# Five-stage transformer forward pass with split-precision streamed weights

A Trainium2 kernel in Tile, and a series of changes to it. Each change is traced through the code, then its result is given.

The kernel keeps a residual `x` of 16 feature tiles by 256 tokens on chip and runs five stages over it: `even`, `odd`, `mix`, `cross` and `ffn`. Weights stream from HBM in the order of the flat list `plan` into a ring of `raw` tiles; ScalarE rounds each half-block to a float32r `hi` tile and VectorE forms the remainder `lo`. `mtile` and `wide` take weight units strictly by the counter `self.uo` and accumulate hi and lo products in PSUM. Evacuations and side work are Python generators that `sub` advances between matmuls, so the place where each one yields decides the order in which instructions are issued. Semaphores follow from tracked tile accesses, and slots of a tag pass from tile to tile in the order of first writes.

## The inputs

The reference program's inputs, by name, type and shape:

~~~text
x: float32 [1, 256, 2048]
even_norm: float32 [1, 2048]
even_w_in: float32 [1, 2048, 7168]
even_b_glu: float32 [1, 2048]
even_w_dw: float32 [1, 31, 1024]
even_b_dw: float32 [1, 1024]
even_conv_ln_g: float32 [1, 1024]
even_conv_ln_b: float32 [1, 1024]
even_w_pw: float32 [1, 1024, 1024]
even_b_pw: float32 [1, 1024]
even_w_out: float32 [1, 2048, 2048]
odd_norm: float32 [1, 2048]
odd_w_in: float32 [1, 2048, 2896]
odd_q_norm: float32 [1, 512]
odd_w_qb: float32 [1, 512, 2048]
odd_kv_norm: float32 [1, 256]
odd_w_uk: float32 [1, 16, 128, 256]
odd_w_uv: float32 [1, 16, 256, 128]
odd_w_iq: float32 [1, 512, 1024]
odd_ik_ln_g: float32 [1, 64]
odd_ik_ln_b: float32 [1, 64]
odd_w_out: float32 [1, 2048, 2048]
final_norm: float32 [2048]
mem_2: float32 [1, 256, 2048]
mix_norm_2: float32 [1, 2048]
w_mix_in_2: float32 [1, 2048, 7184]
gdn_conv_2: float32 [1, 4, 3072]
gdn_a_log_2: float32 [1, 8]
gdn_dt_bias_2: float32 [1, 8]
gdn_out_norm_2: float32 [1, 128]
sc_conv_2: float32 [1, 3, 1024]
w_mix_out_2: float32 [1, 2048, 2048]
xattn_norm_2: float32 [1, 2048]
mem_norm_2: float32 [1, 2048]
w_xq_2: float32 [1, 2048, 2048]
w_xk_2: float32 [1, 2048, 2048]
w_xv_2: float32 [1, 2048, 2048]
w_xo_2: float32 [1, 2048, 2048]
ffn_norm_2: float32 [1, 2048]
w_ffn_up_2: float32 [1, 2048, 11264]
ffn_conv_2: float32 [1, 3, 11264]
w_ffn_down_2: float32 [1, 5632, 2048]
final_norm_2: float32 [2048]
~~~

## The kernel

This version passes the check below. Parts that the changes do not touch are left out, as marked.

~~~python
from collections import deque
from contextlib import ExitStack
import numpy as np
import concourse.bass as bass
from concourse import mybir
F32 = mybir.dt.float32
F32R = mybir.dt.float32r
AF = mybir.ActivationFunctionType
OP = mybir.AluOpType
AX = mybir.AxisListType
P = 128
T = 256
EPS = 1e-6
NEG = -1e30
LOW = -1e38
TAKEN = -3e38
UNITS = 16
VEC = [
    ("even_norm", 16), ("b_glu", 16), ("b_dw", 8), ("ln_g", 8), ("ln_b", 8), ("b_pw", 8), ("w_dw", 248),
    ("odd_norm", 16), ("q_norm", 4), ("kv_norm", 2), ("ik_g", 1), ("ik_b", 1), ("final_norm", 16),
    ("mix_norm", 16), ("gdn_conv", 96), ("out_norm", 1), ("sc_conv", 24), ("a_log", 8), ("dt_bias", 8),
    ("xattn_norm", 16), ("mem_norm", 16), ("ffn_norm", 16), ("ffn_conv", 264), ("final_norm_2", 16),
]
VOFF = {}
# ... lines 25 to 28 left out
NVEC = _o
def masks():
# ... lines 31 to 35 left out
    utri = ((row <= col) & same(64)).astype(np.float64)
    blk = same(64).astype(np.float64)
    mincl = np.where((row <= col) & same(64), 0.0, NEG)
    low = []
    for b in (1, 2, 4, 8, 16, 32):
        low.append((same(2 * b) & ((row // b) % 2 == 1) & ((col // b) % 2 == 0)).astype(np.float64))
    c0 = np.concatenate([np.eye(P), causal384], 1).astype(np.float32)
    c1 = np.concatenate([utri, blk, mincl, low[0].T] + low, 1).astype(np.float32)
    return c0, c1
def units(w):
    k, m = w.shape
    return w.reshape(k // P, P, m // P, P).transpose(2, 0, 1, 3).reshape(-1, P, P)
def pack(u, n=UNITS):
    return np.ascontiguousarray(u.reshape(-1, n, P, P).transpose(0, 2, 1, 3).reshape(-1, P, n * P))
def pack_wide(w, nk):
    k, m = w.shape
    return np.ascontiguousarray(
        w.reshape(k // (P * nk), nk, P, m // 512, 512).transpose(3, 0, 2, 1, 4).reshape(-1, P, nk * 512))
def cols(v):
    return v.reshape(-1, P).T
def feature_major(a):
    return np.ascontiguousarray(a.T.reshape(-1, P, a.shape[0]).transpose(1, 0, 2))
def layout(i):
    even_in = i["even_w_in"][0]
    odd_in = i["odd_w_in"][0]
    odd_in = np.concatenate([odd_in[:, :848], np.zeros((2048, 48), np.float32), odd_in[:, 848:]], 1)
    mix_in = i["w_mix_in_2"][0]
    mix_in = np.concatenate(
        [mix_in[:, :4096], mix_in[:, 4112:], mix_in[:, 4096:4112], np.zeros((2048, 112), np.float32)], 1)
    def late_first(w):
        return np.concatenate([w[1024:], w[:1024]], 0)
    qb = units(i["odd_w_qb"][0]).reshape(8, 2, 4, P, P)
    uk = np.stack([units(i["odd_w_uk"][0, h].T) for h in range(16)]).reshape(8, 2, 2, P, P)
# ... lines 69 to 78 left out
        "ik_b": np.concatenate([i["odd_ik_ln_b"][0]] * 2)[:, None],
        "final_norm": cols(i["final_norm"]), "mix_norm": cols(i["mix_norm_2"][0]),
        "gdn_conv": taps(i["gdn_conv_2"][0]), "out_norm": cols(i["gdn_out_norm_2"][0]),
        "sc_conv": taps(i["sc_conv_2"][0]),
        "a_log": np.broadcast_to(i["gdn_a_log_2"][0], (P, 8)),
        "dt_bias": np.broadcast_to(i["gdn_dt_bias_2"][0], (P, 8)),
        "xattn_norm": cols(i["xattn_norm_2"][0]), "mem_norm": cols(i["mem_norm_2"][0]),
        "ffn_norm": cols(i["ffn_norm_2"][0]), "ffn_conv": taps(i["ffn_conv_2"][0]),
        "final_norm_2": cols(i["final_norm_2"]),
    }
    c0, c1 = masks()
    return {
        "x": feature_major(i["x"][0]), "mem": feature_major(i["mem_2"][0]),
        "vec": np.ascontiguousarray(np.concatenate([v[n] for n, _ in VEC], 1)),
        "c0": c0, "c1": c1,
        "even_in": pack(units(np.concatenate([even_in[:, :5120], even_in[:, 6144:]], 1))),
        "even_v": pack_wide(even_in[:, 5120:6144], 4), "even_pw": pack(units(i["even_w_pw"][0])),
        "even_out": pack(units(late_first(i["even_w_out"][0]))),
        "odd_in": pack(units(odd_in)), "odd_iq": pack(units(i["odd_w_iq"][0])),
        "odd_heads": pack(heads.reshape(-1, P, P)), "odd_out": pack(units(i["odd_w_out"][0])),
        "mix_in": pack(units(mix_in)), "mix_out": pack(units(late_first(i["w_mix_out_2"][0]))),
        "xq": pack(units(i["w_xq_2"][0])), "xk": pack(units(i["w_xk_2"][0])), "xv": pack_wide(i["w_xv_2"][0], 4),
        "xo": pack(units(i["w_xo_2"][0])), "up": pack(units(i["w_ffn_up_2"][0])),
        "down": pack(down.reshape(-1, P, P)),
    }
class XT:
    def __init__(self, ap):
        self.ap, self.done = ap, set()
class Program:
    AHEAD = 3
    RAW = 5
    CONV = 1.6
    def __init__(self, nc, tc, ctx, d, out):
        self.nc, self.tc, self.ctx, self.d, self.out = nc, tc, ctx, d, out
        pool = lambda name, bufs=1, **k: ctx.enter_context(tc.tile_pool(name=name, bufs=bufs, **k))
        self.const = pool("const")
        self.ring = pool("ring")
        self.big = pool("big")
        self.tmp = pool("tmp")
        self.psum = pool("psum", space=bass.MemoryType.PSUM)
        self.tasks, self.bg, self.credit, self.rate = [], deque(), 0.0, 0
        self.evs, self.r_ok = [], True
        self.plan, self.half, self.high = [], [], []
        self.raws, self.loaded = {}, 0
        self.uo = 0
        self.n = 0
    def name(self, s):
        self.n += 1
        return f"{s}_{self.n}"
    def t(self, pool, tag, shape, bufs=1, dt=F32):
        return pool.tile(list(shape), dt, tag=tag, name=self.name(tag), bufs=bufs)
    def ps(self, tag="sd", bufs=4):
        return self.psum.tile([P, 512], F32, tag=tag, name=self.name(tag), bufs=bufs)
    def v(self, name, i=0, n=1):
        o, _ = VOFF[name]
        return self.vec[:, o + i:o + i + n]
    def load(self):
        if self.loaded < 2 * len(self.plan):
            b, h = divmod(self.loaded, 2)
            name, b = self.plan[b]
            r = self.t(self.ring, "raw", (P, 1024), bufs=self.RAW)
            self.nc.sync.dma_start(r, self.d[name][b][:, h * 1024:(h + 1) * 1024])
            self.raws[self.loaded] = r
            self.loaded += 1
    def split_hi(self):
        hi = self.t(self.ring, "hi", (P, 1024), bufs=self.AHEAD + 2, dt=F32R)
        self.nc.scalar.activation(hi, self.raws[len(self.high)], AF.Copy)
        self.high.append(hi)
    def split(self):
        n = len(self.half)
        if len(self.high) == n:
            self.split_hi()
        lo = self.t(self.ring, "lo", (P, 1024), bufs=self.AHEAD + 1, dt=F32R)
        self.nc.vector.tensor_sub(lo, self.raws.pop(n), self.high[n].bitcast(F32))
        self.half.append((self.high[n], lo))
        self.load()
    def unit(self, width=1):
        n, o = divmod(self.uo, 8)
        last = 2 * len(self.plan)
        while len(self.half) < min(n + 1 + self.AHEAD, last):
            self.split()
        if o >= 4 and len(self.high) < min(n + 2 + self.AHEAD, last):
            self.split_hi()
        self.uo += width
        hi, lo = self.half[n]
        if n:
            self.half[n - 1] = self.high[n - 1] = None
        s = slice(o * P, (o + width) * P)
        return hi[:, s], lo[:, s]
    def sub(self):
        for e in list(self.evs):
            if (self.r_ok or not e[1]) and next(e[0], True):
                self.evs.remove(e)
        self.credit = self.credit + self.rate if self.bg else 0.0
        while self.bg and self.credit >= 1:
            self.credit -= 1
            g = self.bg.popleft()
            if next(g, True) is None:
                self.bg.insert(min(1, len(self.bg)), g)
        for g in list(self.tasks):
            if next(g, True):
                self.tasks.remove(g)
    def until(self, ready):
        while not ready():
            self.sub()
    def mtile(self, xt, nk, ev, r=False):
        mm = self.nc.tensor.matmul
        ps = self.ps("mm", 3)
        for i in range(nk):
            self.until(lambda: i in xt.done)
            hi, lo = self.unit()
            x = xt.ap[:, i, :]
            if i == 0:
                mm(ps, hi, x, start=True, stop=False)
                mm(ps[:, :T], lo, x[:, :T], start=False, stop=False)
            else:
                mm(ps[:, :T], lo, x[:, :T], start=False, stop=False)
                mm(ps, hi, x, start=False, stop=i == nk - 1)
            if i % 4 == 3 and i < nk - 1:
                self.sub()
        self.evs.append((ev(ps), r))
        self.sub()
    def wide(self, xt, nk, width, n0=0):
# ... lines 202 to 204 left out
        for k in range(nk):
            self.until(lambda: k in xt.done)
            hi, lo = self.unit(width)
            for t in range(2):
                a, b = (xt.ap[:, k, o + t * P:o + (t + 1) * P] for o in (0, T))
                mm(ps[t][:, :n], a, hi, start=k == 0, stop=False)
                mm(ps[t][:, :n], b, hi, start=False, stop=False)
                mm(ps[t][:, :n], a, lo, start=False, stop=k == nk - 1)
            self.sub()
        return ps
    def merge(self, ps, out=None, r=False):
        nc = self.nc
        t = self.t(self.tmp, "eva", (P, T), 3)
        nc.scalar.activation(t, ps[:, T:], AF.Copy)
        yield
        y = self.t(self.tmp, "evb", (P, T), 3) if out is None else out
        if r:
            nc.vector.tensor_add(t, ps[:, :T], t)
            nc.vector.tensor_mul(y, t, self.r)
        else:
            nc.vector.tensor_add(y, ps[:, :T], t)
        return y
    def hilo(self, xt, k, y):
        h = xt.ap[:, k, :T]
        self.nc.scalar.activation(h, y, AF.Copy)
        yield
        self.nc.vector.tensor_sub(xt.ap[:, k, T:], y, h.bitcast(F32))
        xt.done.add(k)
    def bcast_row(self, out, col, t, rhs=None):
        self.nc.tensor.matmul(out[:, t * P:(t + 1) * P], col.to_broadcast([P, P]),
                              self.ident if rhs is None else rhs, start=True, stop=True)
    def col_sums(self, out, c0, tiles):
        for t in range(2):
            for j, a in enumerate(tiles):
                self.nc.tensor.matmul(out[:, c0 + t:c0 + t + 1], a[:, t * P:(t + 1) * P], self.ones,
                                      start=j == 0, stop=j == len(tiles) - 1)
    def power(self, out, a):
        self.nc.gpsimd.tensor_tensor(out=out, in0=a, in1=self.mhalf[:, :a.shape[-1]], op=OP.pow)
    def start_norm(self, n=1):
        self.acc = [self.t(self.tmp, f"acc{j}", (P, T), 1) for j in range(n)]
        self.summed = 0
    def fin_x(self, m, ps, xt, gain, scales=(None,)):
# ... lines 247 to 266 left out
    def rsqrt_mean(self, out, ps, n):
        self.nc.vector.tensor_scalar(out, ps, 1.0 / n, EPS, op0=OP.mult, op1=OP.add)
        self.power(out, out)
    def make_r(self):
# ... lines 271 to 281 left out
        for t in range(2):
            self.bcast_row(ps, c[:, 2 + t:3 + t], t)
        self.r = self.t(self.tmp, "r", (P, T), 2)
        nc.scalar.activation(self.r, ps[:, :T], AF.Copy)
        self.r_ok = True
    def make_r2(self):
        nc = self.nc
        self.r_ok = False
        while self.summed < 16:
            yield
        ps = self.ps()
        self.col_sums(ps, 0, self.acc[:1])
        self.col_sums(ps, 2, self.acc[1:])
        c = self.t(self.tmp, "rc", (P, 8), 3)
        nc.vector.tensor_copy(c[:, 6:8], ps[:, 2:4])
        self.rsqrt_mean(c[:, 2:4], ps[:, 0:2], 2048)
# ... lines 298 to 307 left out
        for t in range(2):
            self.bcast_row(ps, c[:, 2 + t:3 + t], 2 + t)
        self.r = self.t(self.tmp, "r", (P, T), 2)
        r1 = self.t(self.tmp, "r", (P, T), 2)
        nc.scalar.activation(self.r, ps[:, :T], AF.Copy)
        nc.scalar.activation(r1, ps[:, T:], AF.Copy)
        self.r_ok = True
        for m in range(16):
# ... lines 316 to 318 left out
    def attn_head(self, pool, qt, kt, vt, mask, scales, done):
# ... lines 320 to 325 left out
        c = self.t(pool, "sc", (P, 8), 2)
        halves = (slice(0, P), slice(P, 384))
        for t, h in enumerate(halves):
            nc.vector.scalar_tensor_tensor(s[:, h], ps[:, h], scales[t], mask[:, h], op0=OP.mult, op1=OP.add)
        for t, h in enumerate(halves):
            nc.vector.tensor_reduce(c[:, t:t + 1], s[:, h], axis=AX.X, op=OP.max, negate=True)
        yield
        for t, h in enumerate(halves):
            nc.scalar.activation(s[:, h], s[:, h], AF.Exp, bias=c[:, t:t + 1], accum_out=c[:, 2 + t:3 + t])
        yield
        nc.vector.reciprocal(c[:, 4:6], c[:, 2:4])
        for t, h in enumerate(halves):
            nc.vector.tensor_scalar(s[:, h], s[:, h], c[:, 4 + t:5 + t], None, op0=OP.mult)
        yield
        ps = self.ps()
        for j in range(3):
            nc.tensor.transpose(ps[:, j * P:(j + 1) * P], s[:, j * P:(j + 1) * P], self.ident)
        pt = self.t(pool, "pt", (P, 384), 2)
        nc.scalar.activation(pt, ps[:, :384], AF.Copy)
        yield
        ps = self.ps()
        mm(ps[:, :T], vt[0], pt[:, :T], start=True, stop=False)
        mm(ps[:, P:T], vt[1], pt[:, T:], start=False, stop=True)
        yield from done(ps)
    def setup(self):
        nc = self.nc
        self.x = self.big.tile([P, 16, T], F32, tag="x", name="x")
        self.vec = self.const.tile([P, NVEC], F32, name="vec")
        c0 = self.const.tile([P, 512], F32, name="c0")
        self.ident, self.causal = c0[:, :P], c0[:, P:]
        self.ones = self.const.tile([P, 1], F32, name="ones")
        self.mhalf = self.const.tile([P, 8], F32, name="mhalf")
        nc.gpsimd.memset(self.ones, 1.0)
        nc.gpsimd.memset(self.mhalf, -0.5)
        nc.sync.dma_start(self.vec, self.d["vec"])
        nc.scalar.dma_start(self.x[:, 0:4, :], self.d["x"][:, 0:4, :])
        self.load()
        for j in range(1, 4):
            nc.scalar.dma_start(self.x[:, 4 * j:4 * j + 4, :], self.d["x"][:, 4 * j:4 * j + 4, :])
        self.load()
        self.load()
        nc.sync.dma_start(c0, self.d["c0"])
        while self.loaded < self.RAW:
            self.load()
    def new_xt(self, pool=None, tag="xt", n=16, bufs=2):
        return XT(self.t(pool or self.big, tag, (P, n, 2 * T), bufs, F32R))
    def first_xt(self):
        nc = self.nc
        xt = self.new_xt()
        self.start_norm()
        sq = [self.t(self.tmp, f"sq{j}", (P, T), 1) for j in range(1)]
        for j in range(4):
            for m in range(4 * j, 4 * j + 4):
                g = self.v("even_norm", m)
                nc.scalar.activation(xt.ap[:, m, :T], self.x[:, m, :], AF.Copy, scale=g)
                nc.vector.scalar_tensor_tensor(xt.ap[:, m, T:], self.x[:, m, :], g, xt.ap[:, m, :T].bitcast(F32),
                                               op0=OP.mult, op1=OP.subtract)
                xt.done.add(m)
            if j == 0:
                self.split()
                self.split()
        def stats():
            for m in range(16):
                sq = self.acc[0] if m == 0 else self.t(self.tmp, "sq0", (P, T), 1)
                nc.scalar.activation(sq, self.x[:, m, :], AF.Square)
                if m:
                    nc.vector.tensor_add(self.acc[0], self.acc[0], sq)
                self.summed += 1
                if m % 4 == 3:
                    yield
        self.tasks += [stats(), self.make_r()]
        next(self.tasks[1])
        return xt
    def even(self, xt):
        nc = self.nc
        with self.tc.tile_pool(name="even", bufs=1) as pool:
# ... lines 402 to 410 left out
            def conv(i):
                a = y[:, i, :]
                nc.vector.tensor_scalar(a, u[:, i, 0:T], w(i, 0), self.v("b_dw", i), op0=OP.mult, op1=OP.add)
                yield
                for j in range(1, 31):
                    nc.vector.scalar_tensor_tensor(a, u[:, i, j:j + T], w(i, j), a, op0=OP.mult, op1=OP.add)
                    yield
                convs[0] += 1
            sg = {}
            def ev_gt(i, ps):
                z = yield from self.merge(ps, r=True)
                yield
                sg[i] = self.t(pool, "sg", (P, T), 2)
                nc.scalar.activation(sg[i], z, AF.Sigmoid, bias=self.v("b_glu", 8 + i))
            def ev_val(i, ps):
                z = yield from self.merge(ps, r=True)
                nc.vector.scalar_tensor_tensor(u[:, i, 30:], z, self.v("b_glu", i), sg.pop(i), op0=OP.add, op1=OP.mult)
                self.bg.append(conv(i))
            def ev_gate(i, ps):
                z = yield from self.merge(ps, r=True)
                yield
                nc.scalar.activation(sga[:, i, :], z, AF.Silu)
            xp = XT(None)
            normed = []
            def ln():
                while convs[0] < 8:
                    yield
                yield
# ... lines 439 to 446 left out
                for j in range(4):
                    a = y[:, 2 * j:2 * j + 2, :]
                    nc.vector.tensor_sub(a, a, ps[:, None, :T].to_broadcast([P, 2, T]))
                sq = self.t(pool, "u", (P, 8, T))
                for j in range(4):
                    yield
                    nc.scalar.activation(sq[:, 2 * j:2 * j + 2, :], y[:, 2 * j:2 * j + 2, :], AF.Square)
                yield
                ps = self.ps()
                self.col_sums(ps, 0, [sq[:, i, :] for i in range(8)])
                self.rsqrt_mean(c[:, 4:6], ps[:, 0:2], 1024)
                yield
# ... lines 459 to 480 left out
            def ev_q(h, ps):
                hd[h, "q"] = yield from self.merge(ps, out=self.t(pool, "q", (P, T), 2))
            def ev_k(h, ps):
                hd[h, "k"] = yield from self.merge(ps, out=self.t(pool, "k", (P, T), 2), r=True)
            def ev_bg(h, ps):
                z = yield from self.merge(ps, r=True)
                yield
                g = self.t(pool, "sgb", (P, T), 2)
                nc.scalar.activation(g, z, AF.Silu)
                self.tasks.append(head(h, g))
            def head(h, g):
                q, k = (hd.pop((h, w)) for w in ("q", "k"))
                def done(ps):
                    o = self.t(pool, "oh", (P, T), 1)
                    nc.vector.tensor_mul(o, ps[:, :T], g)
                    yield
                    yield from self.hilo(yt, h, o)
                vt = [val[:, t, h * P:(h + 1) * P] for t in range(2)]
                yield from self.attn_head(pool, q, k, vt, self.causal, rs, done)
            def ev_pw(i, ps):
                z = yield from self.merge(ps)
                nc.vector.scalar_tensor_tensor(z, z, self.v("b_pw", i), sga[:, i, :], op0=OP.add, op1=OP.mult)
                yield
                yield from self.hilo(yt, 8 + i, z)
# ... lines 505 to 528 left out
    def odd(self, xt):
        nc = self.nc
        mm = nc.tensor.matmul
        with self.tc.tile_pool(name="odd", bufs=1) as pool:
# ... lines 533 to 542 left out
            ok = set()
            def norm(src, n, dst, gain, acc):
                for j in range(n):
                    sq = acc if j == 0 else self.t(self.tmp, "sq0", (P, T), 1)
# ... lines 547 to 565 left out
            def ev_cq(m, ps):
                yield from self.merge(ps, out=cq[m], r=True)
                if m == 3:
                    self.tasks.append(norm(cq, 4, cqx, "q_norm", self.t(pool, "s", (P, T), 2)))
            def ev_ckv(m, ps):
                yield from self.merge(ps, out=ckv[m], r=True)
                if m == 1:
                    self.tasks.append(norm(ckv, 2, ckx, "kv_norm", self.t(pool, "s", (P, T), 2)))
            def ev_ik(ps):
                z = yield from self.merge(ps, out=self.t(pool, "pt", (P, T), 2), r=True)
                self.tasks.append(ik_norm(z))
# ... lines 577 to 608 left out
            def ev_gate(h, ps):
                z = yield from self.merge(ps, r=True)
                yield
                sg[h] = self.t(pool, "sg", (P, T), 12)
                nc.scalar.activation(sg[h], z, AF.Silu)
            def gates(*hs):
                for h in hs:
                    self.mtile(xt, 16, lambda ps: ev_gate(h, ps), True)
            scored = [0]
            def ev_iq(j, ps):
                z = yield from self.merge(ps, out=self.t(pool, "q", (P, T), 3))
                self.tasks.append(index(j, z))
# ... lines 621 to 640 left out
            def topk():
                c = self.t(pool, "top", (P, 16))
                nc.vector.scalar_tensor_tensor(score, self.causal, LOW / NEG, score, op0=OP.mult, op1=OP.add)
                for _ in range(8):
                    for s, o in ((slice(0, P), 0), (slice(P, 384), 8)):
                        nc.vector.max(out=c[:, o:o + 8], in_=score[:, s])
                        nc.vector.match_replace(out=score[:, s], in_to_replace=c[:, o:o + 8], in_values=score[:, s],
                                                imm_value=TAKEN)
                    yield
                nc.vector.tensor_scalar(mask, score, 2 * LOW, NEG, op0=OP.is_gt, op1=OP.mult)
                nc.vector.tensor_add(mask, mask, self.causal)
                ok.add("mask")
            hd = {}
            def ev_q(h, w, ps):
                hd[h, w] = yield from self.merge(ps, out=self.t(pool, w, (P, T), 3))
            def head(h, e, v):
                for _ in range(2 + 2 * e):
                    yield
                q, k = hd.pop((h, "q")), hd.pop((h, "k"))
                def done(ps):
                    o = self.t(pool, "oh", (P, T), 2)
                    nc.vector.tensor_mul(o, ps[:, :T], sg.pop(h))
                    yield
                    yield from self.hilo(yt, h, o)
                vs = [v[:, t, e * P:(e + 1) * P] for t in range(2)]
                yield from self.attn_head(pool, q, k, vs, mask, (128.0 ** -0.5,) * 2, done)
# ... lines 667 to 692 left out
    def mix(self, xt):
        nc = self.nc
        mm = nc.tensor.matmul
        with self.tc.tile_pool(name="mix", bufs=1) as pool:
# ... lines 697 to 709 left out
            def ev_ba(ps):
                z = yield from self.merge(ps, out=self.t(pool, "og", (P, T)), r=True)
                self.tasks.append(gates(z))
# ... lines 713 to 747 left out
            def causal_conv(z, w, n, y):
                nc.scalar.activation(y, z[:, 3:], AF.Copy, scale=w(n - 1))
                yield
                for j in range(n - 2, -1, -1):
                    o = 3 - (n - 1 - j)
                    nc.vector.scalar_tensor_tensor(y, z[:, o:o + T], w(j), y, op0=OP.mult, op1=OP.add)
            self.nz = 0
            def padded():
                self.nz += 1
                return zp[self.nz % 3]
# ... lines 758 to 770 left out
            def ev_z(h, ps):
                z = yield from self.merge(ps, r=True)
                yield
                g = self.t(pool, "sz", (P, T), 3)
                nc.scalar.activation(g, z, AF.Silu)
                state[h][2] = g
            free = {"solve": True, "scan": True}
            def take(what):
                while not free[what]:
                    yield
                free[what] = False
            def head(h):
# ... lines 783 to 845 left out
                def level(lv):
                    al = self.t(pool, "al", (P, T), 2)
                    nc.vector.tensor_mul(tri(al), tri(a), both(low[lv]))
                    return al
# ... lines 850 to 884 left out
                for n in range(4):
# ... lines 886 to 891 left out
                    if n:
                        mm(pv[rows, :P], wn[:, cs], st, start=False, stop=True)
                    nc.scalar.activation(vn[rows, s], pv[rows, :P], AF.Copy)
                    yield
                    if n < 3:
# ... lines 897 to 901 left out
                    if n < 3:
                        new = self.t(pool, "st", (P, P), 2)
                        if n:
                            nc.vector.scalar_tensor_tensor(new, st, egr[:, n * 64 + 63:n * 64 + 64], pn[:, :P],
                                                           op0=OP.mult, op1=OP.add)
                        else:
                            nc.vector.tensor_copy(new, pn[:, :P])
                        st = new
                sq = self.t(pool, "al", (P, T), 2)
                og = self.t(pool, "og", (P, T), 1)
                nc.scalar.activation(sq, po[:, :T], AF.Square)
                nc.scalar.activation(og, po[:, :T], AF.Copy, scale=self.v("out_norm"))
                yield
                ps = self.ps()
                self.col_sums(ps, 0, [sq])
                nc.vector.tensor_scalar(c[:, 14:16], c[:, 4:6], P ** -0.5, None, op0=OP.mult)
                nc.vector.tensor_mul(c[:, 16:18], c[:, 14:16], c[:, 14:16])
# ... lines 919 to 925 left out
                for t in range(2):
                    self.bcast_row(ps, c[:, 20 + t:21 + t], t)
                while state[h][2] is None:
                    yield
                nc.vector.tensor_mul(og, og, ps[:, :T])
                nc.vector.tensor_mul(og, og, state.pop(h)[2])
                yield
                yield from self.hilo(yt, 8 + h, og)
                free["scan"] = True
            sc = {}
            def ev_sc(i, e, ps):
                if e == 0:
                    sc[i] = yield from self.merge(ps, out=self.t(pool, "scc", (P, T), 1), r=True)
                elif e == 1:
# ... lines 940 to 944 left out
                    yield from causal_conv(z, lambda j: self.v("sc_conv", i * 3 + j), 3, sc[i])
                else:
                    z = yield from self.merge(ps, r=True)
                    yield
                    yield
                    nc.vector.tensor_mul(z, z, sc.pop(i))
                    yield
                    yield from self.hilo(yt, i, z)
            self.mtile(xt, 16, ev_ba, True)
            for kind, i in self.mix_order():
                if kind == "h":
                    for e in range(3):
                        self.mtile(xt, 16, lambda ps: ev_qkv(i, e, ps), True)
                    self.mtile(xt, 16, lambda ps: ev_z(i, ps), True)
                else:
                    for e in range(3):
                        self.mtile(xt, 16, lambda ps: ev_sc(i, e, ps), True)
            self.until(lambda: len(yt.done) == 16)
        return yt
    @staticmethod
    def mix_order():
        return [("h", 0), ("h", 1), ("h", 2), ("s", 0), ("h", 3), ("s", 1), ("h", 4), ("s", 2), ("h", 5), ("s", 3),
                ("h", 6), ("s", 4), ("h", 7), ("s", 5), ("s", 6), ("s", 7)]
    def cross(self, xt):
        nc = self.nc
        mm = nc.tensor.matmul
        scale = 512.0 ** -0.5
        with self.tc.tile_pool(name="cross", bufs=1) as pool:
            mem = self.t(pool, "mv", (P, 16, T))
            for j in range(4):
                nc.sync.dma_start(mem[:, 4 * j:4 * j + 4, :], self.d["mem"][:, 4 * j:4 * j + 4, :])
            memx = self.new_xt()
            q = self.t(pool, "q", (P, 16, T))
            ready = []
            def mem_norm():
                acc = self.t(pool, "macc", (P, T), 2)
                for m in range(16):
                    sq = acc if m == 0 else self.t(pool, "msq", (P, T), 1)
                    nc.scalar.activation(sq, mem[:, m, :], AF.Square)
                    if m:
                        nc.vector.tensor_add(acc, acc, sq)
                    if m % 2:
                        yield
                ps = self.ps()
                self.col_sums(ps, 0, [acc])
                c = self.t(self.tmp, "rc", (P, 8), 3)
                self.rsqrt_mean(c[:, 2:4], ps[:, 0:2], 2048)
                yield
                yield
                ps = self.ps()
                for t in range(2):
                    self.bcast_row(ps, c[:, 2 + t:3 + t], t)
                r = self.t(pool, "macc", (P, T), 2)
                nc.vector.tensor_copy(r, ps[:, :T])
                for m in range(16):
                    nc.vector.scalar_tensor_tensor(mem[:, m, :], mem[:, m, :], self.v("mem_norm", m), r,
                                                   op0=OP.mult, op1=OP.mult)
                    yield
                    yield from self.hilo(memx, m, mem[:, m, :])
                    yield
            self.tasks.append(mem_norm())
            def ev_q(m, ps):
                yield from self.merge(ps, out=q[:, m, :], r=True)
            for m in range(16):
                self.mtile(xt, 16, lambda ps: ev_q(m, ps), True)
            self.until(lambda: len(memx.done) == 16)
            val = self.t(pool, "mv", (P, 2, 2048))
            for n in range(4):
                ps = self.wide(memx, 16, 4)
                for t in range(2):
                    nc.scalar.activation(val[:, t, n * 512:(n + 1) * 512], ps[t], AF.Copy)
            yt = self.new_xt()
            def head(h, kt):
                yield
                ps = self.ps()
                for t in range(2):
                    for j in range(4):
                        mm(ps[:, t * T:(t + 1) * T], q[:, 4 * h + j, t * P:(t + 1) * P], kt[:, j, :],
                           start=j == 0, stop=j == 3)
                p = self.t(pool, "p", (P, 2, T), 2)
                c = self.t(pool, "pc", (P, 8), 2)
                nc.vector.tensor_reduce(c[:, 0:2], ps.rearrange("p (t k) -> p t k", t=2), axis=AX.X, op=OP.max)
                nc.vector.tensor_scalar(c[:, 0:2], c[:, 0:2], -scale, None, op0=OP.mult)
# ... lines 1028 to 1039 left out
                pt = self.t(pool, "pt", (P, 2, T), 2)
                nc.scalar.activation(pt.rearrange("p k q -> p (k q)"), ps, AF.Copy)
                for j in range(4):
                    yield
# ... lines 1044 to 1048 left out
                    nc.vector.tensor_copy(o, ps[:, :T])
                    self.evs.append((self.hilo(yt, f, o), False))
            def ev_k(h, j, kt, ps):
                yield from self.merge(ps, out=kt[:, j, :])
                if j == 3:
                    self.tasks.append(head(h, kt))
            for h in range(4):
                kt = self.t(pool, "kt", (P, 4, T), 2)
                for j in range(4):
                    self.mtile(memx, 16, lambda ps: ev_k(h, j, kt, ps))
            self.until(lambda: len(yt.done) == 16)
        return yt
    def ffn(self, xt):
        nc = self.nc
        with self.tc.tile_pool(name="ffn", bufs=1) as pool:
# ... lines 1064 to 1066 left out
            def ev_up(i, e, hid, k, ps):
# ... lines 1068 to 1071 left out
                w = lambda j: self.v("ffn_conv", (e * 44 + i) * 3 + j)
                nc.scalar.activation(y, z[:, 2:], AF.Copy, scale=w(2))
                yield
                nc.vector.scalar_tensor_tensor(y, z[:, 1:1 + T], w(1), y, op0=OP.mult, op1=OP.add)
                nc.vector.scalar_tensor_tensor(y, z[:, 0:T], w(0), y, op0=OP.mult, op1=OP.add)
                if e == 0:
                    yield
                    nc.scalar.activation(y, y, AF.Silu)
                    sg[i] = y
                else:
                    nc.vector.tensor_mul(y, y, sg.pop(i))
                    yield
                    yield from self.hilo(hid, k, y)
            for half in range(2):
                hid = self.new_xt(pool, "hid", 22, 1)
                for k in range(22):
                    for e in range(2):
                        self.mtile(xt, 16, lambda ps: ev_up(half * 22 + k, e, hid, k, ps), True)
                self.start_norm()
                for m in range(16):
                    self.mtile(hid, 22, lambda ps: self.fin_x(m, ps, None, None, (None,) if half else ()))
            self.until(lambda: self.summed == 16)
            for _ in self.make_r():
                pass
            for m in range(16):
                x = self.x[:, m, :]
                nc.vector.scalar_tensor_tensor(x, x, self.v("final_norm_2", m), self.r, op0=OP.mult, op1=OP.mult)
                if m % 4 == 3:
                    nc.sync.dma_start(self.out[:, m - 3:m + 1, :], self.x[:, m - 3:m + 1, :])
    def out_proj(self, yt, gain_name, gain=None, scales=None):
        nxt = self.new_xt()
        self.start_norm(1 if scales is None else 2)
        for m in range(16):
            g = self.v(gain_name, m) if gain is None else gain[:, m:m + 1]
            sc = (None,) if scales is None else (None, scales(m))
            self.mtile(yt, 16, lambda ps: self.fin_x(m, ps, nxt, g, sc))
        return nxt
    def dump(self):
        self.until(lambda: self.summed == 16 and not self.tasks)
        self.nc.sync.dma_start(self.out, self.x)
    def run(self, last=None):
        plan = self.plan
        blk = lambda n, *bs: plan.extend((n, b) for b in bs)
        for i in range(8):
            blk("even_in", 8 + i, i)
        blk("even_v", *range(8))
        blk("even_in", *range(16, 24))
        for h in range(8):
            blk("even_in", 24 + h, 32 + h, 40 + h)
        blk("even_pw", *range(4))
        blk("even_out", *range(16))
        blk("odd_in", *range(10))
        blk("odd_iq", 0, 1)
        blk("odd_in", *range(10, 17))
        for j in range(8):
            blk("odd_heads", j)
            if j < 6:
                blk("odd_in", 17 + j)
        blk("odd_out", *range(16))
        blk("mix_in", 56)
        for kind, i in self.mix_order():
            if kind == "h":
                blk("mix_in", i, 8 + i, 16 + i, 24 + i)
            else:
                blk("mix_in", 40 + i, 48 + i, 32 + i)
        blk("mix_out", *range(16))
        blk("xq", *range(16))
        blk("xv", *range(16))
        blk("xk", *range(16))
        blk("xo", *range(16))
        for half in range(2):
            for k in range(22):
                blk("up", half * 22 + k, 44 + half * 22 + k)
            blk("down", *range(half * 22, half * 22 + 22))
        self.setup()
        xt = self.first_xt()
        yt = self.even(xt)
        xt = self.out_proj(yt, "odd_norm")
        if last == "even":
            return self.dump()
        self.tasks.append(self.make_r())
        yt = self.odd(xt)
        gain = self.t(self.const, "g12", (P, 16))
        nc = self.nc
        nc.vector.tensor_mul(gain, self.v("final_norm", 0, 16), self.v("mix_norm", 0, 16))
        xt = self.out_proj(yt, None, gain, lambda m: self.v("final_norm", m))
        if last == "odd":
            return self.dump()
        self.tasks.append(self.make_r2())
        yt = self.mix(xt)
        xt = self.out_proj(yt, "xattn_norm")
        if last == "mix":
            return self.dump()
        self.tasks.append(self.make_r())
        yt = self.cross(xt)
        xt = self.out_proj(yt, "ffn_norm")
        if last == "xattn":
            return self.dump()
        self.tasks.append(self.make_r())
        self.ffn(xt)
def build(nc, a, last=None):
    import concourse.tile as tile
    d = {n: nc.dram_tensor(n, v.shape, mybir.dt.from_np(v.dtype), kind="ExternalInput").ap() for n, v in a.items()}
    out = nc.dram_tensor("out", (P, 16, T), F32, kind="ExternalOutput").ap()
    with tile.TileContext(nc) as tc, ExitStack() as ctx:
        ctx.enter_context(tc.manual_schedule())
        Program(nc, tc, ctx, d, out).run(last)
def kernel(**inputs):
    import concourse.bacc as bacc
    from concourse.bass_utils import run_bass_kernel_spmd
    a = layout({n: np.asarray(v) for n, v in inputs.items()})
    nc = bacc.Bacc("TRN2", target_bir_lowering=False, num_devices=1)
    build(nc, a)
    r = run_bass_kernel_spmd(nc, [a], core_ids=[0])
    return np.ascontiguousarray(r.results[0]["out"].transpose(2, 1, 0).reshape(1, T, 2048))
~~~

## The check

Each version is built for the chip and then run in the instruction-level simulator with its race detector on. The run must end, and the outputs must be finite and agree with the reference within bounds. A version can fail by a data race (a PSUM bank conflict among them), a semaphore race, a deadlock, NaN or inf, wrong values, a read of memory that it has not written, or a refusal by the build. The simulator fills memory that was never written with NaN and refuses most reads of bytes that still belong to an earlier tile. Tile gives a tile its slot at its first write; tiles of one tag take their slots in the order in which the code first writes them, while other ready work may be reordered; a deadlock over slots is found when the kernel is built.

## Change 1, to the kernel above

~~~diff
--- before.py
+++ after.py
@@ -106,7 +106,6 @@
         self.ap, self.done = ap, set()
 class Program:
     AHEAD = 3
-    RAW = 5
     CONV = 1.6
     def __init__(self, nc, tc, ctx, d, out):
         self.nc, self.tc, self.ctx, self.d, self.out = nc, tc, ctx, d, out
@@ -118,7 +117,7 @@
         self.psum = pool("psum", space=bass.MemoryType.PSUM)
         self.tasks, self.bg, self.credit, self.rate = [], deque(), 0.0, 0
         self.evs, self.r_ok = [], True
-        self.plan, self.half, self.high = [], [], []
+        self.plan, self.half, self.halves = [], [], 0
         self.raws, self.loaded = {}, 0
         self.uo = 0
         self.n = 0
@@ -133,36 +132,33 @@
         o, _ = VOFF[name]
         return self.vec[:, o + i:o + i + n]
     def load(self):
-        if self.loaded < 2 * len(self.plan):
-            b, h = divmod(self.loaded, 2)
-            name, b = self.plan[b]
-            r = self.t(self.ring, "raw", (P, 1024), bufs=self.RAW)
-            self.nc.sync.dma_start(r, self.d[name][b][:, h * 1024:(h + 1) * 1024])
+        if self.loaded < len(self.plan):
+            name, b = self.plan[self.loaded]
+            r = self.t(self.ring, "raw", (P, UNITS * P), bufs=3)
+            self.nc.sync.dma_start(r, self.d[name][b])
             self.raws[self.loaded] = r
             self.loaded += 1
-    def split_hi(self):
-        hi = self.t(self.ring, "hi", (P, 1024), bufs=self.AHEAD + 2, dt=F32R)
-        self.nc.scalar.activation(hi, self.raws[len(self.high)], AF.Copy)
-        self.high.append(hi)
     def split(self):
-        n = len(self.half)
-        if len(self.high) == n:
-            self.split_hi()
+        b, h = divmod(len(self.half), 2)
+        if b >= len(self.plan):
+            return
+        r = self.raws[b][:, h * 1024:(h + 1) * 1024]
+        hi = self.t(self.ring, "hi", (P, 1024), bufs=self.AHEAD + 1, dt=F32R)
         lo = self.t(self.ring, "lo", (P, 1024), bufs=self.AHEAD + 1, dt=F32R)
-        self.nc.vector.tensor_sub(lo, self.raws.pop(n), self.high[n].bitcast(F32))
-        self.half.append((self.high[n], lo))
-        self.load()
+        self.nc.scalar.activation(hi, r, AF.Copy)
+        self.nc.vector.tensor_sub(lo, r, hi.bitcast(F32))
+        self.half.append((hi, lo))
+        if h:
+            del self.raws[b]
+            self.load()
     def unit(self, width=1):
         n, o = divmod(self.uo, 8)
-        last = 2 * len(self.plan)
-        while len(self.half) < min(n + 1 + self.AHEAD, last):
+        while len(self.half) < min(n + 1 + self.AHEAD, 2 * len(self.plan)):
             self.split()
-        if o >= 4 and len(self.high) < min(n + 2 + self.AHEAD, last):
-            self.split_hi()
         self.uo += width
         hi, lo = self.half[n]
         if n:
-            self.half[n - 1] = self.high[n - 1] = None
+            self.half[n - 1] = None
         s = slice(o * P, (o + width) * P)
         return hi[:, s], lo[:, s]
     def sub(self):
@@ -363,10 +359,8 @@
         for j in range(1, 4):
             nc.scalar.dma_start(self.x[:, 4 * j:4 * j + 4, :], self.d["x"][:, 4 * j:4 * j + 4, :])
         self.load()
+        nc.sync.dma_start(c0, self.d["c0"])
         self.load()
-        nc.sync.dma_start(c0, self.d["c0"])
-        while self.loaded < self.RAW:
-            self.load()
     def new_xt(self, pool=None, tag="xt", n=16, bufs=2):
         return XT(self.t(pool or self.big, tag, (P, n, 2 * T), bufs, F32R))
     def first_xt(self):
~~~

The change loads weights as whole 2048-column blocks into three `raw` slots instead of 1024-column halves into five, removes `split_hi`, and cuts `hi` to `AHEAD + 1` slots. Two things are to be checked: whether every matmul reading half `n - 1` is issued before `split` writes the `hi` and `lo` tiles reusing its slots, and whether `raws[b]` is loaded before, and kept through, both its splits.

`unit` runs its `while` loop when the first unit of half n is asked for, and `split` then writes `hi` and `lo` of half n + 3. Each tag has `AHEAD + 1` = 4 slots, so these are the slots of half n - 1. `mtile` and `wide` issue all matmuls of a unit before they call `unit` again, so every reader of half n - 1 is already in the program. The new writes wait only on earlier work.

`setup` calls `load` three times, for blocks 0, 1 and 2. `split` reads `self.raws[b]` at h = 0 and h = 1, and only after the second pair of reads does it run `del self.raws[b]` and load block b + 3. When block b is first split, b blocks are finished and b + 3 are loaded, so the entry exists, and three live blocks fit three slots.

The ring's size also holds: 3 × 8 KiB of `raw` plus 4 × 4 KiB each of `hi` and `lo` is 56 KiB per partition, equal to the former 5 + 5 + 4 tiles of 4 KiB.

Verdict: it passes the check.

Result: the version passed the check.

## Change 2, to the kernel above

~~~diff
--- before.py
+++ after.py
@@ -363,10 +363,8 @@
         for j in range(1, 4):
             nc.scalar.dma_start(self.x[:, 4 * j:4 * j + 4, :], self.d["x"][:, 4 * j:4 * j + 4, :])
         self.load()
+        nc.sync.dma_start(c0, self.d["c0"])
         self.load()
-        nc.sync.dma_start(c0, self.d["c0"])
-        while self.loaded < self.RAW:
-            self.load()
     def new_xt(self, pool=None, tag="xt", n=16, bufs=2):
         return XT(self.t(pool or self.big, tag, (P, n, 2 * T), bufs, F32R))
     def first_xt(self):
~~~

The change makes `setup` issue three `raw` loads instead of `RAW`, with the `c0` transfer placed before the third, and leaves the ring at five slots. Two things are to be checked: whether `raws[len(self.high)]` is always loaded when `split_hi` runs one half ahead of `split`, and whether the one `load` per `split` brings in every remaining half of `plan` before it is needed.

`split_hi` reads `self.raws[len(self.high)]`. `setup` loads halves 0, 1 and 2, and every `split` ends in one `self.load()`, so `self.loaded` equals `len(self.half)` + 3 until the plan is exhausted. In `unit` the `while` brings `self.half` to n + 4, and the `o >= 4` branch then reads index n + 4, while halves through n + 6 are loaded. From inside `split` the index is `len(self.half)`, again below `self.loaded`. `self.raws.pop(n)` removes only an entry whose `hi` has been written, so the entry read is always present.

Half k, for k of 3 or more, is loaded by the split of half k - 3, which comes before every use of half k. The guard in `load` and the bound `last` both stop at `2 * len(self.plan)`. `raws` never holds more than three entries, within five slots.

The Trainium skill's DMA page says that completion on a queue is not FIFO, but readers of `self.ident` wait for the `c0` transfer itself and each split for its own `raw`, so exchanging the two issues is harmless.

Verdict: it passes the check.

Result: the version passed the check.

## Change 3, on top of change 1

~~~diff
--- before.py
+++ after.py
@@ -1114,9 +1114,9 @@
             blk("even_in", 24 + h, 32 + h, 40 + h)
         blk("even_pw", *range(4))
         blk("even_out", *range(16))
-        blk("odd_in", *range(10))
+        blk("odd_in", *range(9))
         blk("odd_iq", 0, 1)
-        blk("odd_in", *range(10, 17))
+        blk("odd_in", *range(9, 17))
         for j in range(8):
             blk("odd_heads", j)
             if j < 6:
~~~

The change moves block 9 of `odd_in` in `plan` from just before the two `odd_iq` blocks to just after them. Two things are to be checked: whether the order of `plan` matches the order in which `odd` calls `mtile` for its gates and for `ev_iq`, and whether every block from `odd_in` 10 onward keeps the position at which `unit` reaches it.

`load` walks `plan` by index, and `unit` hands out units by the counter `self.uo` alone; no `mtile` call names a block. The blocks ahead of `odd` number 16 + 8 + 8 + 24 + 4 + 16 = 76. The calls in `odd` are fitted to the plan of the version it starts from, with `odd_in` 9 at position 85 and `odd_iq` 0 and 1 at 86 and 87. The diff edits no call, yet 85 and 86 now hold the `odd_iq` blocks and 87 holds `odd_in` 9. Plan and calls disagree over units 1360 to 1407.

From there on, 9 + 2 + 1 blocks occupy the same 12 positions as 10 + 2 did. `odd_in` 10 stays at position 88, unit 1408, and everything after it is aligned.

All blocks are 128 by 2048, so each load, split and matmul stays legal and finite. The column tile meant for `odd_in` 9 is computed with the weights of `odd_iq` 0, and the index queries that `ev_iq` passes to `index(j, z)` come from `odd_iq` 1 and `odd_in` 9. The stage computes with unrelated weights, and the output values are wrong.

Verdict: it gives wrong values.

Result: the version gave wrong values.

~~~text
output 0 (1, 256, 2048): relative error 9.869e-01 (under 2e-2 is asked for); farthest at (0, 233, 411): -20.34303092956543 for 21.03249168395996
~~~
